# A change to a kernel

A Trainium2 kernel in Tile for eight cores. Each change is traced through the code before it is run; then its result is given, and at the end why.

## The inputs

From the reference program:

~~~python
D_MODEL = 1024
BATCH = 1
SEQ = 512
DEPTH = 1
SB_HEADS = 8
SB_HEAD_DIM = 64
SB_WIDTH = SB_HEADS * SB_HEAD_DIM
SB_BLOCK = 128
POOL_WINDOWS = (2, 4, 8, 16)
POOL_GROUPS = 4
POOL_GROUP_DIM = 64
POOL_WIDTH = POOL_GROUPS * POOL_GROUP_DIM
GM_GROUPS = 4
GM_GROUP_DIM = 64
GM_WIDTH = GM_GROUPS * GM_GROUP_DIM
GM_CHUNK = 128
N_BRANCH = 3
D_FF = 4 * D_MODEL
RMS_EPS = 1e-6
IN_SIZES = (SB_WIDTH, SB_WIDTH, SB_WIDTH, POOL_WIDTH, GM_WIDTH, GM_WIDTH, N_BRANCH * D_MODEL)
D_IN = sum(IN_SIZES)
IN_SPLITS = tuple(int(s) for s in np.cumsum(IN_SIZES)[:-1])
kernel_name = "hybrid_stickbreak_pool_gmlp_block"
_drawn_inputs = setup_float32
def setup_float32(seed: int = 0) -> dict:
    key = jax.random.key(0)
    ks = jax.random.split(key, 18)
    def nrm(k, shape, scale):
        return jax.random.normal(k, shape, jnp.float32) * scale
    def gain(k, shape):
        return 1.0 + 0.05 * jax.random.normal(k, shape, jnp.float32)
    return {
        "x": nrm(ks[0], (BATCH, SEQ, D_MODEL), 1.0),
        "w_in": nrm(ks[1], (DEPTH, D_MODEL, D_IN), D_MODEL ** -0.5),
        "w_pool": nrm(ks[2], (DEPTH, POOL_GROUPS, POOL_GROUP_DIM, POOL_GROUP_DIM), POOL_GROUP_DIM ** -0.5),
        "pool_scale": gain(ks[3], (DEPTH, POOL_WIDTH)),
        "gm_gain": gain(ks[4], (DEPTH, GM_WIDTH)),
        "w_spatial": nrm(ks[5], (DEPTH, GM_GROUPS, GM_CHUNK, GM_CHUNK), GM_CHUNK ** -0.5),
        "b_spatial": gain(ks[6], (DEPTH, GM_GROUPS, GM_CHUNK)),
        "w_br_sb": nrm(ks[7], (DEPTH, SB_WIDTH, D_MODEL), SB_WIDTH ** -0.5),
        "w_br_pool": nrm(ks[8], (DEPTH, POOL_WIDTH, D_MODEL), POOL_WIDTH ** -0.5),
        "w_br_gm": nrm(ks[9], (DEPTH, GM_WIDTH, D_MODEL), GM_WIDTH ** -0.5),
        "w_out": nrm(ks[10], (DEPTH, D_MODEL, D_MODEL), D_MODEL ** -0.5),
        "g_mix_pre": gain(ks[11], (DEPTH, D_MODEL)),
        "g_mix_post": gain(ks[12], (DEPTH, D_MODEL)),
        "g_ff_pre": gain(ks[13], (DEPTH, D_MODEL)),
        "g_ff_post": gain(ks[14], (DEPTH, D_MODEL)),
        "w_ff_in": nrm(ks[15], (DEPTH, D_MODEL, D_FF), D_MODEL ** -0.5),
        "w_ff_out": nrm(ks[16], (DEPTH, D_FF, D_MODEL), D_FF ** -0.5),
    }
def setup_float32(seed=0):
    import zlib
    import numpy as np
    out = dict(_drawn_inputs(seed))
    spreads = {}
    factors = {'gm_gain': 4.758, 'b_spatial': 3.078}
    for name, (base, spread) in spreads.items():
        noise = np.random.default_rng([zlib.crc32(name.encode()), seed]).standard_normal(out[name].shape)
        drawn = base * np.exp(spread * noise) if base else spread * noise
        out[name] = __import__('jax').numpy.asarray(drawn.astype(out[name].dtype))
    for name, factor in factors.items():
        out[name] = (out[name] * factor).astype(out[name].dtype)
    return out
def setup_inputs():
    return {k: jnp.asarray(v).astype(jnp.bfloat16) for k, v in setup_float32(0).items()}
~~~

## The kernel

This version passes the check below.

~~~python
import numpy as np
import ml_dtypes
from concourse import mybir, bass
from concourse import replica_groups as rg
BF = mybir.dt.bfloat16
F32 = mybir.dt.float32
AF = mybir.ActivationFunctionType
OP = mybir.AluOpType
ET = mybir.EngineType
GROUPS = [list(range(8))]
EPS = 1e-6
S8 = ("core_a", "core_b", "hbm")
LNSET = "natural_log_exp_and_others"
GESET = "gelu_apprx_tanh_and_others"
def input_shard_spec():
    return {
        "x": (None, S8, None),
        "w_spatial": (None, None, "hbm", None),
        "b_spatial": (None, None, "hbm"),
        "w_br_sb": (None, None, S8),
        "w_br_pool": (None, None, S8),
        "w_br_gm": (None, None, S8),
        "w_out": (None, S8, None),
        "w_ff_in": (None, None, S8),
        "w_ff_out": (None, S8, None),
    }
def pool_bands():
    b = np.zeros((2, 80, 4, 64), np.float32)
    for v in range(2):
        for g in range(4):
            w = 2 ** (g + 1)
            for t in range(64):
                n = min(t + 1, w) if v == 0 else w
                b[v, t + 17 - w:t + 17, g, t] = 1.0 / n
                b[v, t + 16, g, t] -= 1.0
    return b.astype(ml_dtypes.bfloat16)
def kernel(tc, ins, outs):
    nc = tc.nc
    with tc.sbuf_pool(name="sb", bufs=1) as sb, tc.psum_pool(name="ps", bufs=1) as pp:
        with tc.manual_schedule(engines={ET.PE, ET.Activation, ET.DVE, ET.SP}):
            body(tc, nc, ins, outs[0], sb, pp)
def body(tc, nc, ins, out, sb, pp):
    V, A, G, T, SP = nc.vector, nc.scalar, nc.gpsimd, nc.tensor, nc.sync
    def bank(i, shape, dt=F32):
        return pp.tile(shape, dt, tag=f"b{i}", name=f"b{i}")
    def st(shape, dt, name):
        return sb.tile(shape, dt, name=name)
    def mm(out, lhsT, rhs, start, stop):
        return T.matmul(out, lhsT, rhs, start=start, stop=stop, skip_group_check=True)
    def after(load, dep):
        tc.add_manual_dep(load.ins, dep.ins.name, mybir.DependencyInfo(mybir.DependencyClass.Sync, mybir.DependencyReason.DATA), reason="order")
    def gather(dst, src, pat, stream, **kw):
        with tc.collective(replica_groups=GROUPS, shared_outs=[dst], sems=1, stream=stream) as cc:
            inc = cc.remote_dma_broadcast_einops(dst, src, remote_sem=cc.sems[0], **pat, **kw)
            cc.wait_inc(cc.sems[0], inc, acquire=[dst])
        return cc.last_trigger
    gr1 = st([8, 128], BF, "gr1")
    A.dma_start(out=gr1[:], in_=ins["g_mix_pre"][0].rearrange("(k p) -> k p", p=128))
    A.preload_act_table_set(LNSET)
    xs = st([64, 1024], BF, "xs")
    SP.dma_start(out=xs[:], in_=ins["x"][0])
    wr = ins["w_in"][0].rearrange("(k p) n -> p k n", p=128)
    wqk = st([128, 8, 128], BF, "wqk")
    wv = st([128, 8, 64], BF, "wv")
    wuv = st([128, 8, 512], BF, "wuv")
    SP.dma_start(out=wuv[:, 0:4], in_=wr[:, 0:4, 1792:2304])
    SP.dma_start(out=wuv[:, 4:8], in_=wr[:, 4:8, 1792:2304])
    pid = nc.partition_id()
    SP.dma_start(out=wqk[:, :, 0:64], in_=wr[:, :, bass.ds(pid * 64, 64)])
    SP.dma_start(out=wqk[:, :, 64:128], in_=wr[:, :, bass.ds(pid * 64 + 512, 64)])
    gr = st([20, 128], BF, "gr")
    for i, nm in enumerate(("g_mix_post", "g_ff_pre")):
        SP.dma_start(out=gr[8 * i:8 * i + 8], in_=ins[nm][0].rearrange("(k p) -> k p", p=128))
    for i, nm in enumerate(("pool_scale", "gm_gain")):
        SP.dma_start(out=gr[16 + 2 * i:18 + 2 * i], in_=ins[nm][0].rearrange("(k p) -> k p", p=128))
    wsp = st([64, 4, 128], BF, "wsp")
    bd = st([128, 2, 128], BF, "bd")
    bb = st([128, 2, 64], BF, "bb")
    ident = st([128, 128], BF, "ident")
    dum = st([128, 512], BF, "dum")
    V.memset(dum[:], 0.0)
    pdum = bank(4, [128, 512])
    def dummies(n, b=None):
        p = pdum if b is None else bank(b, [128, 512])
        for i in range(n):
            mm(p[:], dum[:, 0:128], dum[:], True, True)
    G.memset(ident[:], 0.0)
    G.affine_select(out=ident[:], in_=ident[:], compare_op=OP.not_equal, fill=1.0, base=0, pattern=[[-1, 128]], channel_multiplier=1)
    epst = st([128, 1], F32, "epst")
    V.memset(epst[:], 4 * EPS)
    negm = st([128, 128], BF, "negm")
    G.memset(negm[:], 0.0)
    G.affine_select(out=negm[:], in_=negm[:], compare_op=OP.is_gt, fill=-1e30, base=0, pattern=[[1, 128]], channel_multiplier=-1)
    negu = st([128, 128], BF, "negu")
    G.memset(negu[:], -1.0)
    G.affine_select(out=negu[:], in_=negu[:], compare_op=OP.is_ge, fill=0.0, base=0, pattern=[[-1, 128]], channel_multiplier=1)
    causal = st([64, 192], BF, "causal")
    G.memset(causal[:], 1.0)
    G.affine_select(out=causal[:], in_=causal[:], compare_op=OP.is_ge, fill=0.0, base=-64, pattern=[[1, 192]], channel_multiplier=-1)
    nones = st([128, 128], BF, "nones")
    V.memset(nones[:], -1.0)
    ones = st([128, 128], BF, "ones")
    V.memset(ones[:], 1.0)
    hT = st([128, 8, 528], BF, "hT")
    V.memset(hT[:, :, 0:16], 0.0)
    qT = st([128, 512], BF, "qT")
    kT = st([128, 512], BF, "kT")
    vz = st([128, 4, 128], BF, "vz")
    ss2 = st([64, 2], F32, "ss2")
    scr = st([64, 1024], BF, "scr")
    A.activation(scr[:, 0:512], xs[:, 0:512], AF.Square, accum_out=ss2[:, 0:1])
    V.scalar_tensor_tensor(out=scr[:, 512:1024], in0=xs[:, 512:1024], scalar=1.0 / 1024, in1=xs[:, 512:1024], op0=OP.mult, op1=OP.mult, accum_out=ss2[:, 1:2])
    pg1 = bank(1, [128, 8], BF)
    dummies(3)
    T.transpose(pg1[:], gr1[:], ident[0:8, 0:8])
    g1 = st([128, 8], F32, "g1")
    V.tensor_scalar(out=ss2[:, 1:2], in0=ss2[:, 1:2], scalar1=EPS, scalar2=None, op0=OP.add)
    eps1 = st([64, 1], F32, "eps1")
    V.memset(eps1[:], EPS)
    rsx = st([64, 1], F32, "rsx")
    A.activation(rsx[:], ss2[:, 0:1], AF.Ln, bias=ss2[:, 1:2], scale=1.0 / 1024)
    A.activation(rsx[:], rsx[:], AF.Exp, scale=-0.5)
    A.preload_act_table_set(GESET)
    pw = bank(6, [64, 2, 4, 64], BF)
    V.tensor_copy(g1[:], pg1[:])
    dg = st([64, 64], BF, "dg")
    V.tensor_scalar(out=dg[:], in0=ident[0:64, 0:64], scalar1=rsx[:], scalar2=None, op0=OP.mult)
    px = [bank(b, [128, 4, 64]) for b in (0, 7)]
    for k in range(8):
        mm(px[k // 4][:, k % 4], xs[:, 128 * k:128 * k + 128], dg[:], True, True)
    dummies(1)
    hsr = st([128, 8, 64], BF, "hsr")
    for c in range(4):
        s = slice(2 * c, 2 * c + 2)
        ev1 = V.tensor_tensor(hsr[:, s], px[c // 2][:, 2 * (c % 2):2 * (c % 2) + 2], g1[:, s].unsqueeze(2).to_broadcast([128, 2, 64]), OP.mult)
        trig = gather(hT[:, s, 16:528], hsr[:, s], dict(repeat="R p k f -> S p k (R f)"), f"h{c}")
    ev = st([128, 2, 8, 256], BF, "ev")
    V.memset(qT[64:128], 0.0)
    V.memset(kT[64:128], 0.0)
    V.memset(bd[:], 0.0)
    V.memset(vz[:], 0.0)
    wp = st([128, 8, 256], BF, "wp")
    after(SP.dma_start(out=wv[:], in_=wr[:, :, bass.ds(pid * 64 + 1024, 64)]), ev1)
    SP.dma_start(out=wsp[:], in_=ins["w_spatial"][0].rearrange("g t p -> t g p"))
    SP.dma_start(out=wp[:], in_=wr[:, :, 1536:1792])
    for h in range(2):
        SP.dma_start(out=bb[64 * h:64 * h + 64],
                     in_=ins["b_spatial"][0].rearrange("(t h) s -> h t s", h=2)[h].partition_broadcast(64))
        SP.dma_start(out=bd[64 * h:64 * h + 64, :, 64 * h:64 * h + 64],
                     in_=ins["w_pool"][0].rearrange("(t h) c d -> h c t d", h=2)[h])
    pband = st([80, 4, 64], BF, "pband")
    bands = nc.inline_tensor(pool_bands())
    SP.dma_start(out=pband[:], in_=bands[bass.ds((pid + 7) // 8, 1)].rearrange("v s g t -> s (v g) t"))
    wg = st([128, 3, 8, 128], BF, "wg")
    hp = st([128, 8, 80], BF, "hp")
    with tc.issue_after(trig.ins):
        G.tensor_copy(hp[:, :, 16:80], hsr[:])
    puv = bank(2, [128, 128 + 256])
    pu, pvv = puv[:, 0:128], puv[0:64, 128:384]
    mm(pu[:, 0:64], wuv[:, 0, 0:128], hsr[:, 0], True, False)
    for k in range(8):
        mm(pvv, hsr[:, k], wuv[:, k, 256:512], False, k == 7)
    for k in range(8):
        for t in range(2):
            if k or t:
                mm(pu[:, 64 * t:64 * t + 64], wuv[:, k, 128 * t:128 * t + 128], hsr[:, k], False, k == 7)
    pgv = bank(5, [128, 20], BF)
    T.transpose(pgv[:], gr[:], ident[0:20, 0:20])
    pxo = bank(1, [128, 8, 64], BF)
    for k in range(8):
        T.transpose(pxo[:, k], xs[:, 128 * k:128 * k + 128], ident[0:64, 0:64])
    gu = st([128, 128], F32, "gu")
    gvv = st([64, 256], F32, "gvv")
    A.activation(gvv[:], pvv, AF.Gelu_apprx_tanh)
    A.activation(gu[:], pu, AF.Gelu_apprx_tanh)
    A.preload_act_table_set(LNSET)
    sv = st([64, 1], F32, "sv")
    scv = st([64, 256], F32, "scv")
    V.scalar_tensor_tensor(out=scv[:], in0=gvv[:], scalar=1.0, in1=gvv[:], op0=OP.mult, op1=OP.mult, accum_out=sv[:])
    rsv = st([64, 1], F32, "rsv")
    A.activation(rsv[:], sv[:], AF.Ln, bias=eps1[:], scale=1.0 / 256)
    A.activation(rsv[:], rsv[:], AF.Exp, scale=-0.5)
    pq = [bank(7, [128, 256]), bank(0, [128, 256])]
    order = [(k, i) for k in range(6) for i in (1, 0)] + [(6, 1), (7, 1), (6, 0), (7, 0)]
    for k, i in order:
        mm(pq[i][:], wqk[:, k], hT[:, k, 16 + 256 * i:272 + 256 * i], k == 0, k == 7)
    A.activation(qT[0:64, 256:512], pq[1][0:64], AF.Copy, scale=0.125)
    V.tensor_copy(kT[0:64, 256:512], pq[1][64:128])
    A.activation(qT[0:64, 0:256], pq[0][0:64], AF.Copy, scale=0.125)
    kev = V.tensor_copy(kT[0:64, 0:256], pq[0][64:128])
    vn = st([64, 256], BF, "vn")
    vop = V.tensor_scalar(out=vn[:], in0=gvv[:], scalar1=rsv[:], scalar2=None, op0=OP.mult)
    vall = st([64, 8, 256], BF, "vall")
    gather(vall[:], vn[:], dict(repeat="R p f -> S p R f"), "vn")
    V.tensor_copy(hp[:, :, 0:16], hT[:, :, bass.ds(pid * 64, 16)])
    vch = st([64, 2, 256], BF, "vch")
    after(SP.dma_start(out=wg[:, 2], in_=wr[:, :, bass.ds(pid * 128 + 2304 + 2048, 128)]), vop)
    gvec = st([128, 20], F32, "gvec")
    V.tensor_copy(gvec[:], pgv[:])
    gpost, g2, psc, gmgain = gvec[:, 0:8], gvec[:, 8:16], gvec[:, 16:18], gvec[:, 18:20]
    xo = st([128, 8, 64], BF, "xo")
    V.tensor_copy(xo[:], pxo[:])
    gpg2 = st([128, 8], F32, "gpg2")
    V.tensor_tensor(gpg2[:], gpost, g2, OP.mult)
    xg2 = st([128, 8, 64], F32, "xg2")
    G.tensor_tensor(xg2[:], xo[:], g2.unsqueeze(2).to_broadcast([128, 8, 64]), OP.mult)
    G.tensor_copy(vch[:], vall[:, bass.ds((pid // 2) * 2, 2)])
    units = {0: [(2, 256, 512, 0), (3, 384, 512, 256)],
             1: [(1, 256, 512, 0), (0, 256, 512, 256)],
             2: [(0, 0, 256, 0), (1, 128, 256, 256)]}
    width = {0: 384, 1: 512, 2: 384}
    z = {}
    E = st([128, 3, 512], F32, "E")
    L = st([128, 3, 512], BF, "L")
    at = st([128, 3, 512], BF, "at")
    for b in range(3):
        z[b] = bank(3 + b, [128, width[b]])
        first = True
        for (j, t0, t1, o) in units[b]:
            mm(z[b][:, o:o + t1 - t0], kT[:, 128 * j:128 * j + 128], qT[:, t0:t1], first, False)
            first = False
            if t0 <= 128 * j < t1:
                oo = o + 128 * j - t0
                mm(z[b][:, oo:oo + 128], ident[:], negm[:], False, False)
    def softplus(b):
        w = width[b]
        A.activation(E[:, b, 0:w], z[b][:], AF.Exp)
        A.activation(E[:, b, 0:w], E[:, b, 0:w], AF.Ln, bias=1.0)
        return V.scalar_tensor_tensor(out=L[:, b, 0:w], in0=E[:, b, 0:w], scalar=44.0, in1=z[b][:], op0=OP.min, op1=OP.max)
    def prob(b):
        A.activation(at[:, b, 0:width[b]], z[b][:], AF.Exp)
    wvp = bank(1, [128, 4, 64])
    for n in range(4):
        for k in range(8):
            mm(wvp[:, n], hT[:, k, 16 + 128 * n:144 + 128 * n], wv[:, k], n == 0 and k == 0, k == 7)
    wst = st([64, 2, 4, 64], BF, "wst")
    softplus(0)
    V.tensor_copy(vz[:, :, 0:64], wvp[:])
    after(SP.dma_start(out=wg[:, 0], in_=wr[:, :, bass.ds(pid * 128 + 2304, 128)]), kev)
    SP.dma_start(out=wg[:, 1], in_=wr[:, :, bass.ds(pid * 128 + 2304 + 1024, 128)])
    mm(z[0][:, 256:384], negu[:], L[:, 0, 256:384], False, True)
    mm(z[0][:, 128:256], nones[:], L[:, 0, 256:384], False, False)
    mm(z[0][:, 0:256], negu[:], L[:, 0, 0:256], False, True)
    for m in range(2):
        for g in range(4):
            T.transpose(pw[:, m, g], wsp[:, g, 64 * m:64 * m + 64], ident[0:64, 0:64])
    softplus(1)
    for m in range(2):
        V.tensor_tensor(wst[:, m], pw[:, m], causal[:, bass.ds((pid % 2) * 64 + 64 - 64 * m, 64)].unsqueeze(1).to_broadcast([64, 4, 64]), OP.mult)
    softplus(2)
    prob(0)
    ppl = bank(0, [80, 256])
    def pproj(k0, k1):
        for k in range(k0, k1):
            mm(ppl[:], hp[:, k], wp[:, k], k == 0, k == 7)
    pproj(0, 4)
    for (o, own) in ((0, False), (256, True)):
        mm(z[1][:, o + 128:o + 256], nones[:], L[:, 0, 256:384], False, False)
        mm(z[1][:, o:o + 256], nones[:], L[:, 0, 0:256], False, False)
        if own:
            mm(z[1][:, o:o + 256], nones[:], L[:, 1, 0:256], False, False)
        mm(z[1][:, o:o + 256], negu[:], L[:, 1, o:o + 256], False, True)
    prob(1)
    pproj(4, 8)
    pmx = bank(2, [128, 2, 64])
    for g in range(4):
        q = slice(64 * (g % 2), 64 * (g % 2) + 64)
        for m in range(2):
            mm(pmx[q, g // 2], vch[:, m, 64 * g:64 * g + 64], wst[:, m, g], g < 2 and m == 0, m == 1)
    gm_ = st([128, 2, 64], F32, "gm_")
    gmt = st([128, 2, 64], BF, "gmt")
    V.tensor_tensor(gm_[:], pmx[:], gmgain.unsqueeze(2).to_broadcast([128, 2, 64]), OP.mult)
    V.tensor_tensor(gm_[:], gm_[:], bb[:], OP.add)
    V.tensor_tensor(gmt[:].rearrange("p t f -> p (t f)"), gm_[:].rearrange("p t f -> p (t f)"), gu[:], OP.mult)
    opg = st([128, 4, 512], BF, "opg")
    gather(opg[:, 2:4], gmt[:], dict(repeat="R p t f -> S p t (R f)"), "gm")
    P = st([80, 256], BF, "P")
    pmb = st([128, 2, 64], BF, "pmb")
    mm(z[2][:, 256:384], negu[:], L[:, 2, 256:384], False, True)
    mm(z[2][:, 128:256], nones[:], L[:, 2, 256:384], False, False)
    mm(z[2][:, 0:256], negu[:], L[:, 2, 0:256], False, True)
    prob(2)
    A.preload_act_table_set(GESET)
    def halves(ap):
        return ap.rearrange("p k (r h f) -> p k h r f", h=2, f=32)
    hTv = halves(hT[:, :, 16:528])
    th = st([128, 2, 3, 256], BF, "th")
    sg = st([128, 3, 256], F32, "sg")
    mg = st([128, 2, 3, 256], BF, "mg")
    mT = st([128, 2, 256], BF, "mT")
    pg, br = {}, {}
    def gate(hf, b, bk, ks=(0, 8)):
        if ks[0] == 0:
            pg[hf, b] = bank(bk, [128, 8, 32])
        for k in range(*ks):
            mm(pg[hf, b][:], wg[:, b, k], hTv[:, k, hf], k == 0, k == 7)
        if ks[1] == 8:
            p = pg[hf, b][:].rearrange("p r f -> p (r f)")
            if hf == 0:
                A.activation(th[:, hf, b], p, AF.Tanh, scale=0.5)
            else:
                A.activation(sg[:, b], p, AF.Exp, scale=-1.0)
    def sigmoid(b, part=None):
        if part != 1:
            A.activation(sg[:, b], sg[:, b], AF.Ln, bias=1.0)
        if part != 0:
            A.activation(th[:, 1, b], sg[:, b], AF.Exp, scale=-1.0)
    po = bank(1, [128, 512])
    oT = st([64, 512], BF, "oT")
    osb = st([128, 4, 512], BF, "osb")
    pat_o = dict(repeat="R (p c) f -> S (R p) c f", sizes={"c": 4})
    mm(po[:, 256:512], vz[:, 2], at[:, 0, 0:256], True, False)
    mm(po[:, 384:512], vz[:, 3], at[:, 0, 256:384], False, False)
    mm(po[:, 256:512], vz[:, 1], at[:, 1, 0:256], False, False)
    mm(po[:, 256:512], vz[:, 0], at[:, 1, 256:512], False, True)
    oev0 = V.tensor_copy(oT[:, 256:512], po[0:64, 256:512])
    V.tensor_copy(P[:], ppl[:])
    gather(osb[:, :, 256:512], oT[:, 256:512], pat_o, "oa")
    gate(0, 2, 6, (0, 4))
    mm(po[:, 0:256], vz[:, 0], at[:, 2, 0:256], False, False)
    mm(po[:, 128:256], vz[:, 1], at[:, 2, 256:384], False, True)
    oev = V.tensor_copy(oT[:, 0:256], po[0:64, 0:256])
    gather(osb[:, :, 0:256], oT[:, 0:256], pat_o, "ob")
    pwin = bank(2, [128, 2, 64])
    for g in range(4):
        mm(pwin[64 * (g % 2):64 * (g % 2) + 64, g // 2], P[:, 64 * g:64 * g + 64], pband[:, g], g < 2, True)
    V.tensor_copy(pmb[:], pwin[:])
    gate(0, 2, 6, (4, 8))
    pl = bank(2, [128, 2, 64])
    for t in range(2):
        mm(pl[:, t], bd[:, t], pmb[:, t], t == 0, True)
    plm = st([128, 2, 64], BF, "plm")
    ple = V.tensor_tensor(plm[:], pl[:], psc.unsqueeze(2).to_broadcast([128, 2, 64]), OP.mult)
    gather(opg[:, 0:2], plm[:], dict(repeat="R p t f -> S p t (R f)"), "pl")
    wbs = st([128, 4, 128], BF, "wbs")
    wbp = st([128, 4, 128], BF, "wbp")
    wo = st([128, 1024], BF, "wo")
    gfb = st([128, 256], BF, "gfb")
    SP.dma_start(out=wbp[:, 2:4], in_=ins["w_br_gm"][0].rearrange("(t p) n -> p t n", p=128))
    after(SP.dma_start(out=wbs[:], in_=ins["w_br_sb"][0].rearrange("(P c) n -> P c n", c=4)), oev0)
    after(SP.dma_start(out=wbp[:, 0:2], in_=ins["w_br_pool"][0].rearrange("(t p) n -> p t n", p=128)), oev)
    SP.dma_start(out=wo[:], in_=ins["w_out"][0])
    gfsrc = ins["g_ff_post"][0].rearrange("(q c) -> q c", q=4)
    SP.dma_start(out=gfb[:], in_=gfsrc.partition_broadcast(32))
    w1 = st([128, 8, 512], BF, "w1")
    w2 = st([128, 4, 1024], BF, "w2")
    w1r = ins["w_ff_in"][0].rearrange("(k p) n -> p k n", p=128)
    w2r = ins["w_ff_out"][0].rearrange("(m p) n -> p m n", p=128)
    def load_w1(ks, dep):
        for k in ks:
            ld = SP.dma_start(out=w1[:, 2 * k:2 * k + 2], in_=w1r[:, 2 * k:2 * k + 2])
            if k == ks[0]:
                after(ld, dep)
    def load_w2(ks, dep=None):
        for k in ks:
            ld = SP.dma_start(out=w2[:, k], in_=w2r[:, k])
            if dep is not None and k == ks[0]:
                after(ld, dep)
    load_w1((0, 1), ple)
    quad = st([128, 128], F32, "quad")
    qtab = nc.inline_tensor(np.kron(np.eye(32), np.ones((4, 4))).astype(np.float32))
    SP.dma_start(out=quad[:], in_=qtab[:])
    osv, opv = halves(osb[:]), halves(opg[:])
    def branch(hf, b, bk):
        br[hf, b] = bank(bk, [128, 8, 32])
        nk = 4 if b == 0 else 2
        for k in range(nk):
            lhs = wbs[:, k] if b == 0 else wbp[:, 2 * (b - 1) + k]
            rhs = osv[:, k, hf] if b == 0 else opv[:, 2 * (b - 1) + k, hf]
            mm(br[hf, b][:], lhs, rhs, k == 0, k == nk - 1)
    def gating(hf, b):
        V.scalar_tensor_tensor(out=mg[:, hf, b], in0=th[:, hf, b], scalar=1.0 if hf == 0 else 2.0, in1=br[hf, b][:].rearrange("p r f -> p (r f)"),
                               op0=OP.add if hf == 0 else OP.mult, op1=OP.mult)
    def merge(hf):
        gating(hf, 2)
        gating(hf, 0)
        V.tensor_tensor(mg[:, hf, 2], mg[:, hf, 2], mg[:, hf, 0], OP.add)
        gating(hf, 1)
        V.tensor_tensor(mT[:, hf], mg[:, hf, 1], mg[:, hf, 2], OP.add)
    yo = st([128, 2, 8, 256], BF, "yo")
    ry = st([128, 2, 8, 8, 32], BF, "ry")
    a2a = dict(rearrange="R p n (S f) -> S p R n f")
    sq = st([128, 2, 8, 32], BF, "sq")
    yg = st([128, 2, 8, 32], F32, "yg")
    ygg = st([128, 2, 8, 32], F32, "ygg")
    rs = st([128, 2, 32], F32, "rs")
    hs = st([128, 2, 8, 32], BF, "hs")
    h2 = st([128, 2, 8, 256], BF, "h2")
    py, pss = {}, {}
    def yproj(hf, banks):
        for i in range(4):
            pn = bank(banks[i], [128, 2, 256])
            for n in (2 * i, 2 * i + 1):
                mm(pn[:, n % 2], wo[:, 128 * n:128 * n + 128], mT[:, hf], n % 2 == 0, True)
            ns = slice(2 * i, 2 * i + 2)
            if i % 2 == 0:
                A.activation(yo[:, hf, ns], pn[:], AF.Copy)
            else:
                e = V.tensor_copy(yo[:, hf, ns], pn[:])
            gather(ry[:, hf, :, ns], yo[:, hf, ns], a2a, f"y{hf}{i}")
        return e
    def ysum(hf, i, bk, cs=(0, 1)):
        if cs[0] == 0:
            py[hf, i] = bank(bk, [128, 4, 32])
        for c in cs:
            for r in range(8):
                mm(py[hf, i][:, 2 * c:2 * c + 2], ident[:], ry[:, hf, r, 4 * i + 2 * c:4 * i + 2 * c + 2], c == 0 and r == 0, r == 7)
        if cs[-1] == 0:
            return
        h = slice(4 * i, 4 * i + 4)
        A.activation(sq[:, hf, h], py[hf, i][:], AF.Square)
        V.tensor_tensor(ygg[:, hf, h], py[hf, i][:], gpg2[:, h].unsqueeze(2).to_broadcast([128, 4, 32]), OP.mult)
    yt = st([128, 4, 8, 32], BF, "yt")
    yt2 = st([128, 2, 8, 32], BF, "yt2")
    ys = st([128, 8, 32], F32, "ys")
    def ysum_v(hf, i):
        h = slice(4 * i, 4 * i + 4)
        V.tensor_tensor(yt[:, :, h], ry[:, hf, 0:4, h], ry[:, hf, 4:8, h], OP.add)
        V.tensor_tensor(yt2[:, :, h], yt[:, 0:2, h], yt[:, 2:4, h], OP.add)
        V.tensor_tensor(ys[:, h], yt2[:, 0, h], yt2[:, 1, h], OP.add)
        py[hf, i] = ys[:, h]
        A.activation(sq[:, hf, h], py[hf, i], AF.Square)
        V.tensor_tensor(ygg[:, hf, h], py[hf, i], gpg2[:, h].unsqueeze(2).to_broadcast([128, 4, 32]), OP.mult)
    def ystat(hf, bk):
        pss[hf] = bank(bk, [128, 32])
        for n in range(8):
            mm(pss[hf][:], ones[:], sq[:, hf, n], n == 0, n == 7)
        A.activation(rs[:, hf], pss[hf][:], AF.Ln, bias=epst[:], scale=1.0 / 1024)
        A.activation(rs[:, hf], rs[:, hf], AF.Exp, scale=-0.5)
    def hidden(hf):
        f = slice(32 * hf, 32 * hf + 32)
        rsb = rs[:, hf].unsqueeze(1).to_broadcast([128, 4, 32])
        hh = [slice(0, 4), slice(4, 8)]
        for s in hh:
            V.tensor_tensor(ygg[:, hf, s], ygg[:, hf, s], rsb, OP.mult)
        for c, s in enumerate(hh):
            V.tensor_tensor(hs[:, hf, s], ygg[:, hf, s], xg2[:, s, f], OP.add)
            gather(h2[:, hf, s], hs[:, hf, s], dict(repeat="R p k f -> S p k (R f)"), f"d{hf}{c}")
    x2 = st([128, 2, 2, 32, 4], BF, "x2")
    x2n = st([128, 2, 256], BF, "x2n")
    s2 = st([128, 2], F32, "s2")
    ev2 = st([128, 2], F32, "ev2")
    v2 = st([128, 2], F32, "v2")
    scr2 = st([128, 256], F32, "scr2")
    def residual(hf):
        f = slice(32 * hf, 32 * hf + 32)
        rsb = rs[:, hf].unsqueeze(1).to_broadcast([128, 8, 32])
        for i in range(2):
            h = slice(4 * i, 4 * i + 4)
            V.tensor_tensor(yg[:, hf, h], py[hf, i][:] if hf == 0 else py[hf, i], gpost[:, h].unsqueeze(2).to_broadcast([128, 4, 32]), OP.mult)
        V.tensor_tensor(yg[:, hf], yg[:, hf], rsb, OP.mult)
        V.tensor_tensor(x2[:, hf].rearrange("p j f q -> p q j f"), yg[:, hf].rearrange("p (q j) f -> p q j f", j=2), xo[:, :, f].rearrange("p (q j) f -> p q j f", j=2), OP.add)
    def xnat(hf, bk):
        px2 = bank(bk, [128, 2, 128], BF)
        for j in range(2):
            T.transpose(px2[:, j], x2[:, hf, j].rearrange("p f q -> p (f q)"), ident[:])
        V.tensor_copy(x2n[:, hf], px2[:].rearrange("p j f -> p (j f)"))
    hid = st([128, 2, 4, 256], BF, "hid")
    rl = st([128, 2, 4, 256], BF, "rl")
    ph = {}
    def ff1(hf, b, hooks=()):
        ph[hf] = [bank(i, [128, 2, 256]) for i in b]
        order = [(k, m) for k in range(4) for m in range(4)] + [(k, m) for mp in range(2) for k in range(4, 8) for m in (2 * mp, 2 * mp + 1)]
        hooks = dict(hooks)
        for i, (k, m) in enumerate(order):
            mm(ph[hf][m // 2][:, m % 2], w1[:, k, 128 * m:128 * m + 128], h2[:, hf, k], k == 0 and m % 2 == 0, k == 7)
            if i + 1 in hooks:
                hooks[i + 1]()
    def relu(hf, i):
        A.activation(rl[:, hf, 2 * i:2 * i + 2], ph[hf][i][:], AF.Relu)
        V.tensor_tensor(hid[:, hf, 2 * i:2 * i + 2], rl[:, hf, 2 * i:2 * i + 2], rl[:, hf, 2 * i:2 * i + 2], OP.mult)
    gate(0, 0, 7)
    branch(0, 2, 3)
    gate(0, 1, 0, (0, 4))
    branch(0, 0, 4)
    gate(0, 1, 0, (4, 8))
    A.preload_act_table_set(LNSET)
    branch(0, 1, 5)
    merge(0)
    gate(1, 2, 1, (0, 6))
    dep = yproj(0, (2, 6, 7, 0))
    load_w1((2, 3), dep)
    load_w2((0, 1))
    gate(1, 2, 1, (6, 8))
    sigmoid(2)
    gate(1, 0, 3, (0, 6))
    ysum(0, 0, 4, (0,))
    gate(1, 0, 3, (6, 8))
    ysum(0, 0, 4, (1,))
    branch(1, 2, 1)
    ysum(0, 1, 2)
    sigmoid(0)
    branch(1, 0, 7)
    gating(1, 2)
    ystat(0, 0)
    gate(1, 1, 5)
    gating(1, 0)
    G.tensor_tensor(mg[:, 1, 2], mg[:, 1, 2], mg[:, 1, 0], OP.add)
    hidden(0)
    branch(1, 1, 6)
    dummies(3, 0)
    sigmoid(1)
    gating(1, 1)
    V.tensor_tensor(mT[:, 1], mg[:, 1, 1], mg[:, 1, 2], OP.add)
    def hook0():
        dep = yproj(1, (3, 5, 1, 6))
        load_w2((2, 3), dep)
        residual(0)
    def hook1():
        ysum_v(1, 0)
        ysum_v(1, 1)
    ff1(0, (7, 0), ((8, hook0), (20, hook1), (24, lambda: relu(0, 0)), (32, lambda: ystat(1, 1))))
    hidden(1)
    spid = SP.partition_id()
    relu(0, 1)
    yp0 = st([128, 2, 8, 32, 4], BF, "yp0")
    yp1 = st([128, 2, 2, 8, 16, 4], BF, "yp1")
    rec0 = st([128, 2, 8, 128], BF, "rec0")
    rec1 = st([128, 2, 2, 8, 64], BF, "rec1")
    pf = {}
    sf = st([128, 2, 2], F32, "sf")
    fg = st([128, 2, 2, 128], F32, "fg")
    ff = st([128, 2], F32, "ff")
    e2e = dict(rearrange="R p (S x) -> S p R x")
    def collect(hf, sl):
        own, others = ev[sl, hf, 0], ev[sl, hf, 1:8]
        with tc.collective(replica_groups=GROUPS, shared_outs=[others], sems=1, stream=f"f{hf}{sl.start}") as cc:
            for arm in tc.SwitchCoreId([ET.Pool]):
                rank = arm.logical % 8
                node = arm.node_id_4
                def phys(r):
                    return rg.logical_to_physical_core_id(arm.logical - rank + r, node)
                if rank:
                    peer = rg.CoreAddress.from_physical(phys(0))
                    cc.remote_dma(ev[sl, hf, rank], own, remote_sem=cc.sems[0], pid=peer.pnc, routing_id=peer.rid,
                                  dma_engine_mask=rg.get_dma_mask_from_physical(arm.pa.phys, phys(0)))
                else:
                    cc.wait_entry_barrier(synchronizes=[others])
                    total = sum(rg.get_dma_mask_from_physical(phys(r), arm.pa.phys).bit_count() for r in range(1, 8))
                    cc.wait_inc(cc.sems[0], total, acquire=[others])
    ov = out[0].rearrange("(r h s) (q j) -> h (s q) r j", r=8, h=2, q=4)
    ALL = slice(0, 128)
    def evac(eng, dst, pn, f):
        o, i = dst.rearrange("p s f q -> p q s f"), pn[:].rearrange("p q (s f) -> p q s f", f=f)
        if eng is V:
            return V.tensor_copy(o, i)
        else:
            return A.activation(o, i, AF.Copy)
    def ff2a(j, banks, engs):
        pn = [bank(b, [128, 2, 256]) for b in banks]
        order = [(qp, m) for mp in range(2) for qp in range(2) for m in (2 * mp, 2 * mp + 1)] if j == 0 else [(qp, m) for qp in range(2) for m in range(4)]
        for qp, m in order:
            for q in range(2):
                n = 4 * qp + 2 * q + j
                mm(pn[qp][:, q], w2[:, m, 128 * n:128 * n + 128], hid[:, 0, m], m == 0 and q == 0, m == 3)
            if m == 3:
                evac(engs[qp], yp0[:, j, :, :, 2 * qp:2 * qp + 2], pn[qp], 32)
        gather(rec0[:, j], yp0[:, j].rearrange("p s f q -> p (s f q)"), e2e, f"e{j}")
    def ff2b_mm(c, j, pn, b, w, ms):
        for m in ms:
            for q in range(w):
                n = 2 * (b * w + q) + j
                mm(pn[:, q], w2[:, m, 128 * n:128 * n + 128], hid[:, 1, m].rearrange("p (r f) -> p r f", f=32)[:, :, 16 * c:16 * c + 16],
                   m == 0 and q == 0, m == 3)
    def ff2b_send(c, j):
        return gather(rec1[:, c, j], yp1[:, c, j].rearrange("p s f q -> p (s f q)"), e2e, f"e{c}{j}")
    def ff2b(c, j, banks, engs):
        w = 4 // len(banks)
        for b in range(len(banks)):
            pn = bank(banks[b], [128, w, 128])
            ff2b_mm(c, j, pn, b, w, range(4))
            evac(engs[b], yp1[:, c, j, :, :, b * w:b * w + w], pn, 16)
        return ff2b_send(c, j)
    fs1 = st([128, 2, 4, 128], BF, "fs1")
    fs = st([128, 2, 2, 128], BF, "fs")
    def ffpre(j):
        V.tensor_tensor(fs1[:, j], rec0[:, j, 0:4], rec0[:, j, 4:8], OP.add)
        V.tensor_tensor(fs[:, j], fs1[:, j, 0:2], fs1[:, j, 2:4], OP.add)
    def ffsum(hf, j, bk, sl, src, n):
        p = bank(bk, [128, 128])
        for r in range(n):
            mm(p[sl], src[:, r], ident[:], r == 0, r == n - 1)
        A.activation(scr2[sl, 0:128], p[sl], AF.Square, accum_out=sf[sl, hf, j:j + 1])
        V.tensor_tensor(fg[sl, hf, j], p[sl], gfb[sl, 128 * j:128 * j + 128], OP.mult)
    def stat2(hf, bk):
        A.activation(scr2[:], x2n[:, hf], AF.Square, accum_out=s2[:, hf:hf + 1])
        ps2 = bank(bk, [128, 1])
        mm(ps2[:], quad[:], s2[:, hf:hf + 1], True, True)
        h = slice(hf, hf + 1)
        V.tensor_scalar(out=v2[:, h], in0=ps2[:], scalar1=1.0 / 1024, scalar2=EPS, op0=OP.mult, op1=OP.add)
        V.scalar_tensor_tensor(out=ev2[:, h], in0=v2[:, h], scalar=EPS, in1=v2[:, h], op0=OP.mult, op1=OP.mult)
    def final0(hf, sl, bk):
        psf = bank(bk, [128, 1])
        for j in range(2):
            mm(psf[sl], quad[sl, sl], sf[sl, hf, j:j + 1], j == 0, j == 1)
        A.activation(ff[sl, hf:hf + 1], psf[sl], AF.Ln, bias=ev2[sl, hf:hf + 1], scale=1.0 / 1024)
        A.activation(ff[sl, hf:hf + 1], ff[sl, hf:hf + 1], AF.Exp, scale=-0.5)
        V.scalar_tensor_tensor(out=ev[sl, hf, 0], in0=fg[sl, hf].rearrange("p j i -> p (j i)"), scalar=ff[sl, hf:hf + 1], in1=x2n[sl, hf], op0=OP.mult, op1=OP.add)
    def final1(hf, sl, engs, last):
        with tc.issue_after(last.ins):
            collect(hf, sl)
        n = 8 // len(engs)
        with tc.If(spid == 0):
            for i, eng in enumerate(engs):
                eng.dma_start(out=ov[hf, sl, n * i:n * i + n], in_=ev[sl, hf, n * i:n * i + n])
    C0, C1 = slice(0, 64), slice(64, 128)
    ff2a(0, (1, 2), (A, V))
    xnat(0, 6)
    residual(1)
    ff2a(1, (3, 5), (V, A))
    stat2(0, 4)
    ffpre(0)
    def hook2():
        xnat(1, 4)
        ffsum(0, 0, 2, ALL, fs[:, 0], 2)
        ffpre(1)
    def hook3():
        ffsum(0, 1, 6, ALL, fs[:, 1], 2)
    ff1(1, (7, 0), ((16, hook2), (24, lambda: relu(1, 0)), (28, hook3)))
    relu(1, 1)
    pn0, pn1 = bank(3, [128, 4, 128]), bank(5, [128, 4, 128])
    ff2b_mm(0, 0, pn0, 0, 4, (0, 1))
    ff2b_mm(0, 1, pn1, 0, 4, (0, 1))
    final0(0, ALL, 1)
    ff2b_mm(0, 0, pn0, 0, 4, (2, 3))
    evac(V, yp1[:, 0, 0], pn0, 16)
    ff2b_send(0, 0)
    ff2b_mm(0, 1, pn1, 0, 4, (2, 3))
    evac(A, yp1[:, 0, 1], pn1, 16)
    last = ff2b_send(0, 1)
    final1(0, ALL, (SP,), last)
    stat2(1, 4)
    ff2b(1, 0, (0,), (V,))
    last = ff2b(1, 1, (1, 3), (A, V))
    ffsum(1, 0, 4, C0, rec1[:, 0, 0], 8)
    ffsum(1, 1, 6, C0, rec1[:, 0, 1], 8)
    ffsum(1, 0, 2, C1, rec1[:, 1, 0], 8)
    final0(1, C0, 7)
    final1(1, C0, (SP,), last)
    ffsum(1, 1, 5, C1, rec1[:, 1, 1], 8)
    final0(1, C1, 0)
    final1(1, C1, (SP,), last)
~~~

## The check

Each version is built for the chip and then run in the instruction-level simulator with its race detector on. The run must end, and the outputs must be finite and agree with the reference within bounds. A version can fail by a data race, a semaphore race, a deadlock, NaN or inf, wrong values, a read of memory that it has not written, or a refusal by the build. The simulator fills memory that was never written with NaN and refuses most reads of bytes that still belong to an earlier tile. Tile gives a tile its slot at its first write; tiles of one tag take their slots in the order in which the code first writes them, while other ready work may be reordered; a deadlock over slots is found when the kernel is built. The race detector takes semaphore waits and drains, with what follows from them, as order. Queue order serves between TensorE's matmuls and transposes, except in the row-tile case below; on another engine it does not order a compute instruction's write after an earlier compute instruction's read, whatever the distance. It also counts as data races, when nothing orders them, two engines on one PSUM bank and 32-partition quadrant, reads included; two matmuls from different row tiles of one tiling mode into one bank and quadrant; and two Pool instructions in which different Q7 cores both read or both write the same 16 partitions, the cores being counted from each operand's start partition. A wait on an engine's compute instruction covers its earlier compute instructions. Most reads of SBUF or PSUM bytes last written under another tensor's name are refused, padding included.

## Change 1, to the kernel above

~~~diff
--- before.py
+++ after.py
@@ -415,12 +415,11 @@
     ys = st([128, 8, 32], F32, "ys")
     def ysum_v(hf, i):
         h = slice(4 * i, 4 * i + 4)
+        py[hf, i] = ys[:, h]
         V.tensor_tensor(yt[:, :, h], ry[:, hf, 0:4, h], ry[:, hf, 4:8, h], OP.add)
         V.tensor_tensor(yt2[:, :, h], yt[:, 0:2, h], yt[:, 2:4, h], OP.add)
         V.tensor_tensor(ys[:, h], yt2[:, 0, h], yt2[:, 1, h], OP.add)
-        py[hf, i] = ys[:, h]
         A.activation(sq[:, hf, h], py[hf, i], AF.Square)
-        V.tensor_tensor(ygg[:, hf, h], py[hf, i], gpg2[:, h].unsqueeze(2).to_broadcast([128, 4, 32]), OP.mult)
     def ystat(hf, bk):
         pss[hf] = bank(bk, [128, 32])
         for n in range(8):
@@ -428,6 +427,8 @@
         A.activation(rs[:, hf], pss[hf][:], AF.Ln, bias=epst[:], scale=1.0 / 1024)
         A.activation(rs[:, hf], rs[:, hf], AF.Exp, scale=-0.5)
     def hidden(hf):
+        if hf == 1:
+            V.tensor_tensor(ygg[:, 1], ys[:], gpg2[:].unsqueeze(2).to_broadcast([128, 8, 32]), OP.mult)
         f = slice(32 * hf, 32 * hf + 32)
         rsb = rs[:, hf].unsqueeze(1).to_broadcast([128, 4, 32])
         hh = [slice(0, 4), slice(4, 8)]
@@ -467,7 +468,11 @@
             if i + 1 in hooks:
                 hooks[i + 1]()
     def relu(hf, i):
+        relu_a(hf, i)
+        relu_v(hf, i)
+    def relu_a(hf, i):
         A.activation(rl[:, hf, 2 * i:2 * i + 2], ph[hf][i][:], AF.Relu)
+    def relu_v(hf, i):
         V.tensor_tensor(hid[:, hf, 2 * i:2 * i + 2], rl[:, hf, 2 * i:2 * i + 2], rl[:, hf, 2 * i:2 * i + 2], OP.mult)
     gate(0, 0, 7)
     branch(0, 2, 3)
@@ -505,14 +510,13 @@
     def hook0():
         dep = yproj(1, (3, 5, 1, 6))
         load_w2((2, 3), dep)
-        residual(0)
-    def hook1():
-        ysum_v(1, 0)
-        ysum_v(1, 1)
-    ff1(0, (7, 0), ((8, hook0), (20, hook1), (24, lambda: relu(0, 0)), (32, lambda: ystat(1, 1))))
-    hidden(1)
+    ff1(0, (7, 0), ((8, hook0), (24, lambda: relu_a(0, 0))))
     spid = SP.partition_id()
-    relu(0, 1)
+    ysum_v(1, 0)
+    relu_v(0, 0)
+    relu_a(0, 1)
+    ysum_v(1, 1)
+    relu_v(0, 1)
     yp0 = st([128, 2, 8, 32, 4], BF, "yp0")
     yp1 = st([128, 2, 2, 8, 16, 4], BF, "yp1")
     rec0 = st([128, 2, 8, 128], BF, "rec0")
@@ -546,7 +550,7 @@
             return V.tensor_copy(o, i)
         else:
             return A.activation(o, i, AF.Copy)
-    def ff2a(j, banks, engs):
+    def ff2a(j, banks, engs, hook=None):
         pn = [bank(b, [128, 2, 256]) for b in banks]
         order = [(qp, m) for mp in range(2) for qp in range(2) for m in (2 * mp, 2 * mp + 1)] if j == 0 else [(qp, m) for qp in range(2) for m in range(4)]
         for qp, m in order:
@@ -555,6 +559,8 @@
                 mm(pn[qp][:, q], w2[:, m, 128 * n:128 * n + 128], hid[:, 0, m], m == 0 and q == 0, m == 3)
             if m == 3:
                 evac(engs[qp], yp0[:, j, :, :, 2 * qp:2 * qp + 2], pn[qp], 32)
+            if (qp, m) == (1, 1) and hook:
+                hook()
         gather(rec0[:, j], yp0[:, j].rearrange("p s f q -> p (s f q)"), e2e, f"e{j}")
     def ff2b_mm(c, j, pn, b, w, ms):
         for m in ms:
@@ -582,13 +588,13 @@
             mm(p[sl], src[:, r], ident[:], r == 0, r == n - 1)
         A.activation(scr2[sl, 0:128], p[sl], AF.Square, accum_out=sf[sl, hf, j:j + 1])
         V.tensor_tensor(fg[sl, hf, j], p[sl], gfb[sl, 128 * j:128 * j + 128], OP.mult)
-    def stat2(hf, bk):
+    def sq2(hf):
         A.activation(scr2[:], x2n[:, hf], AF.Square, accum_out=s2[:, hf:hf + 1])
-        ps2 = bank(bk, [128, 1])
-        mm(ps2[:], quad[:], s2[:, hf:hf + 1], True, True)
-        h = slice(hf, hf + 1)
-        V.tensor_scalar(out=v2[:, h], in0=ps2[:], scalar1=1.0 / 1024, scalar2=EPS, op0=OP.mult, op1=OP.add)
-        V.scalar_tensor_tensor(out=ev2[:, h], in0=v2[:, h], scalar=EPS, in1=v2[:, h], op0=OP.mult, op1=OP.mult)
+    def stat2(bk):
+        ps2 = bank(bk, [128, 2])
+        mm(ps2[:], quad[:], s2[:], True, True)
+        V.tensor_scalar(out=v2[:], in0=ps2[:], scalar1=1.0 / 1024, scalar2=EPS, op0=OP.mult, op1=OP.add)
+        V.scalar_tensor_tensor(out=ev2[:], in0=v2[:], scalar=EPS, in1=v2[:], op0=OP.mult, op1=OP.mult)
     def final0(hf, sl, bk):
         psf = bank(bk, [128, 1])
         for j in range(2):
@@ -604,32 +610,38 @@
             for i, eng in enumerate(engs):
                 eng.dma_start(out=ov[hf, sl, n * i:n * i + n], in_=ev[sl, hf, n * i:n * i + n])
     C0, C1 = slice(0, 64), slice(64, 128)
-    ff2a(0, (1, 2), (A, V))
-    xnat(0, 6)
-    residual(1)
-    ff2a(1, (3, 5), (V, A))
-    stat2(0, 4)
-    ffpre(0)
+    def hooks():
+        ystat(1, 3)
+        hidden(1)
+    ff2a(0, (1, 2), (A, V), hooks)
+    residual(0)
+    ff2a(1, (6, 5), (A, V))
+    def hook1():
+        xnat(0, 4)
+        ffpre(0)
+        residual(1)
     def hook2():
-        xnat(1, 4)
+        sq2(0)
         ffsum(0, 0, 2, ALL, fs[:, 0], 2)
         ffpre(1)
     def hook3():
-        ffsum(0, 1, 6, ALL, fs[:, 1], 2)
-    ff1(1, (7, 0), ((16, hook2), (24, lambda: relu(1, 0)), (28, hook3)))
+        xnat(1, 4)
+    ff1(1, (7, 0), ((4, hook1), (12, hook2), (20, hook3), (24, lambda: relu(1, 0))))
+    sq2(1)
     relu(1, 1)
     pn0, pn1 = bank(3, [128, 4, 128]), bank(5, [128, 4, 128])
     ff2b_mm(0, 0, pn0, 0, 4, (0, 1))
+    stat2(4)
+    ffsum(0, 1, 6, ALL, fs[:, 1], 2)
     ff2b_mm(0, 1, pn1, 0, 4, (0, 1))
-    final0(0, ALL, 1)
     ff2b_mm(0, 0, pn0, 0, 4, (2, 3))
     evac(V, yp1[:, 0, 0], pn0, 16)
     ff2b_send(0, 0)
+    final0(0, ALL, 1)
     ff2b_mm(0, 1, pn1, 0, 4, (2, 3))
     evac(A, yp1[:, 0, 1], pn1, 16)
     last = ff2b_send(0, 1)
     final1(0, ALL, (SP,), last)
-    stat2(1, 4)
     ff2b(1, 0, (0,), (V,))
     last = ff2b(1, 1, (1, 3), (A, V))
     ffsum(1, 0, 4, C0, rec1[:, 0, 0], 8)
~~~

### Trace

1. The hunks in order.
- `ysum_v`: `py[hf, i] = ys[:, h]` moves up; the `ygg` multiply is removed.
- `hidden`: for `hf == 1`, one multiply `ygg[:, 1] = ys * gpg2`, shape [128, 8, 32].
- `relu` splits into `relu_a` (ScalarE, `rl`) and `relu_v` (VectorE, `hid`).
- `hook0` loses `residual(0)`; `ysum_v(1, *)` and the relus follow `ff1(0, ...)`; `ystat(1)` and `hidden(1)` leave this place.
- `ff2a` gains a hook at `(qp, m) == (1, 1)`.
- `stat2` splits into `sq2(hf)` and one `stat2(bk)` on a [128, 2] tile.
- Tail: `ystat(1, 3)` and `hidden(1)` run in the hook; `residual(0)` follows `ff2a(0)`; `ff2a(1)` takes banks 6, 5; new hook positions 4, 12, 20, 24; `stat2(4)`, `ffsum(0, 1, 6)` and `final0(0)` move.

2. `ygg[:, 1]`. `ys[:, 0:4]` and `ys[:, 4:8]` are written by `ysum_v(1, 0)` and `ysum_v(1, 1)`, both traced before `ff2a(0, ...)`, whose hook calls `hidden(1)`. The product equals the two removed half-products. Both inputs are SBUF fp32 from partition 0. `ry[:, 1]` comes from the gathers of `yproj(1)` in `hook0`, earlier still. All bytes have writers.

3. Relus of half 0. `ff1` order: matmuls 1 to 16 are k 0..3; 17 to 24 finish m 0, 1 (bank 7); 25 to 32 finish m 2, 3 (bank 0). `relu_a(0, 0)` at 24 reads a finished bank 7. `relu_v(0, 0)`, `relu_a(0, 1)`, `relu_v(0, 1)` follow the loop, so `hid[:, 0, 0:4]` is complete before `ff2a(0)`. Both banks are read out before `ff1(1, (7, 0))` writes them again.

4. Hook in `ff2a(0)`. The order for j = 0 is (0,0), (0,1), (1,0), (1,1), (0,2), (0,3), (1,2), (1,3); the hook fires once, after the fourth pair. `ystat(1, 3)` opens a group in bank 3, while the open groups sit in banks 1 and 2. Bank 3 last held a `yproj(1)` tile, evacuated inside `hook0`. `sq[:, 1]` is written by the `ysum_v` calls. The hook itself is sound in its data.

5. The move of `residual(0)`. It reads `py[hf, i][:]` for `hf == 0`. These are PSUM tiles: `ysum(0, 0, 4, (0,))` makes `py[0, 0] = bank(4, ...)`, and `ysum(0, 1, 2)` makes `py[0, 1] = bank(2, ...)`. The pool is `psum_pool(name="ps", bufs=1)` and `bank` sets `tag=f"b{i}"`, so each tag has one slot. A tile holds it until its last accessor is done. In the passing code `residual(0)` ran in `hook0`, well before `ff2a(0, (1, 2), ...)` took tag b2. Now the lines read `ff2a(0, (1, 2), (A, V), hooks)` and then `residual(0)`. Do two b2 tiles live at once?

6. Tag b4 first. After `py[0, 0]`, the next b4 tile is `xnat(0, 4)` in `hook1`, traced after `residual(0)`. `yproj(1, (3, 5, 1, 6))` and `ff1(0, (7, 0))` do not touch it. No overlap there.

7. Tag b2. `ff2a(0)` makes `pn[1] = bank(2, [128, 2, 256])`. Its first write is the matmul at (qp, m) = (1, 0). That write needs the single b2 slot, held by `py[0, 1]`. The release of `py[0, 1]` needs the i = 1 trip of `residual(0)`: `V.tensor_tensor(yg[:, hf, h], py[hf, i][:] ...)` with h = 4:8, which is traced after all of `ff2a(0)`. So the (1, 0) matmul waits on a later-traced VectorE read.

8. Can that read run early? By data alone it needs `py[0, 1]` and `gpost`, both long ready, so a free scheduler could pull it ahead of the (1, 0) matmul. The body runs under `tc.manual_schedule(engines={ET.PE, ET.Activation, ET.DVE, ET.SP})`. The name, the list including DVE and PE, and the hand interleaving by hooks throughout the kernel point to program order being kept on these queues. The Trainium skill, "PSUM — Partial Sum Buffer", states that the VectorE queue is strict FIFO and that matmuls start and complete in program order.

9. The cycle under program order. VectorE instructions traced between the (1, 0) matmul and `residual(0)`:
- `hidden(1)` in the hook. Its `ygg * rsb` needs `rs[:, 1]`, which needs the `ystat(1, 3)` matmuls, queued on TensorE behind the (1, 0) and (1, 1) matmuls.
- `evac(engs[1], ...)` with `engs = (A, V)`: a VectorE copy out of `pn[1]` itself at (1, 3).
Chain: matmul (1, 0) waits on the b2 slot; the slot waits on the `residual(0)` read; that read sits behind the VectorE copy of `pn[1]`; the copy waits on matmul (1, 3), behind (1, 0). The cycle closes, and a deadlock over slots is found when the kernel is built.

10. Among the remaining tiles, by tag. b1: `ff2a(0)` `pn[0]`, then `final0(0, ALL, 1)`, then `ff2b(1, 1)`, each read out before the next. b6: `ff2a(1)`, then `ffsum(0, 1, 6)`. b5: `ff2a(1)`, then `pn1`. b3: `pss[1]`, then `pn0`, then `ff2b(1, 1)`. b4: `xnat(0)`, `xnat(1)`, `stat2`, `ffsum(1, 0, 4)`. b2 later: `ffsum(0, 0, 2)` after the evacuation. None of these overlaps.

11. `ff1(1)` hooks. `hook1` at 4: `xnat(0, 4)` reads `x2[:, 0]` from `residual(0)`; `ffpre(0)` reads `rec0[:, 0]`; `residual(1)` reads `ys` and `rs[:, 1]`. `hook2` at 12: `sq2(0)` reads `x2n[:, 0]`; `ffpre(1)` reads `rec0[:, 1]` from `ff2a(1)`. `hook3` at 20 reads `x2[:, 1]`. The bf16 transposes land in bank 4, away from the open groups in banks 7 and 0. Each read has an earlier writer.

12. `stat2(4)`. `s2[:, 0]` and `s2[:, 1]` are written by `sq2(0)` and `sq2(1)` before it. `quad` [128, 128] fp32 against `s2` [128, 2] fp32 gives [128, 2], within one bank. It clears bits only in bank 4, while `pn0` accumulates in bank 3. `final0(0, ALL, 1)` comes after `stat2(4)` and `ffsum(0, 1, 6)`, so `ev2` and `sf[:, 0, 0:2]` are ready. No SBUF tile is added.

13. Weighing. The one fault found is the overlap of `py[0, 1]` and `pn[1]` on the single slot of tag b2. With program order kept on VectorE and TensorE, it forms a wait cycle found at build, before any run. The open point is the strictness of the manual schedule: if the `residual(0)` read were hoisted, the version would pass, since every other place closes. The forecast is a deadlock over the b2 slot.

Verdict before the run: it deadlocks (chance of passing: 10 in 100).

### Result

The version deadlocked.

~~~text
concourse.bass_interp.DeadlockException: Deadlock detected!
Tile b2_823 (needed by I-828, InstMatmult from kernel.py::49) is waiting for a slot of tag 'b2' (without tag= or offset=, a tile's tag is its name) of pool 'ps' (bufs=1); all of that tag's slots are held by b2_652.
If the tiles on a line above must be live at the same time, raise bufs= for their tag or give some of them another tag.
Core 0, ins I-829, InstMatmult from kernel.py::49 deadlocked waiting for instruction I-828, InstMatmult from kernel.py::49 to start in instruction I-829
[cut]
~~~

## Trying a fix

Steps 7 and 9 found this: b2_823 is `pn[1]` of `ff2a(0, ...)`, and b2_652, by its tag's order, is `py[0, 1]`. I-828 awaits that slot. The tile needs a bank already read out: b7, freed by `relu_a(0, 0)`, keeps `residual(0)` late.

~~~diff
--- before.py
+++ after.py
@@ -614,5 +614,5 @@
         ystat(1, 3)
         hidden(1)
-    ff2a(0, (1, 2), (A, V), hooks)
+    ff2a(0, (1, 7), (A, V), hooks)
     residual(0)
     ff2a(1, (6, 5), (A, V))
~~~

The last reader of `ph[0][0]` in b7 is `relu_a(0, 0)`, before `ff2a(0)`; VectorE copies `pn[1]` out before `ff1(1, (7, 0))` takes b7 again. Tag b2 then passes from `py[0, 1]` to `ffsum(0, 0, 2)`, after `residual(0)`. No tile or byte is added. The remaining risk is a second fault in the reordered tail that the build stop hid; the tags and queues recounted there show none. Chance of passing: 88 in 100.

The patched version passed the check.

The pass confirms that the overlap on tag b2 was the only fault the check objected to; the patched version was not run on a chip. The patch cures the fault: bank 7 is already read out, so no wait cycle forms. It keeps the whole reordering, but `ff1(1, (7, 0))` now also waits for the VectorE copy out of bank 7. Moving `residual(0)` before `ff2a(0, ...)` would be another place to mend; that was not run.

## Why change 1 failed

The message names the rule: tiles of one tag that are live together need more slots than `bufs=1` gives. A slot frees only after its tile's last accessor. In the passing kernel the same banks `(1, 2)` were safe because `residual(0)` ran in `hook0`, before `ff2a(0)` was traced, so its reads waited on nothing that `ff2a(0)` does.

On a chip. The build stops while the instructions are being ordered, so no program exists and nothing reaches a chip.

The trace in hindsight. Steps 5, 7 and 9 decided it, and they hold: the delayed read, the single slot and the VectorE copy that closes the cycle. Step 8 inferred from the name `tc.manual_schedule` and the hand interleaving that program order is kept; the result bears that out for this read, which was not pulled ahead of the blocked matmul. The open point in step 13 is settled the same way. Step 1 puts all the relus after `ff1(0, ...)`, but `relu_a(0, 0)` stays in its hook at 24, as step 3 has it; nothing turned on this.

To carry over. When a change delays the last access of a tile, list every later tile of the same tag that is first written between the old and the new position of that access. If the tag's `bufs` cannot hold them all, and the delayed access waits, through a queue kept in program order or through data, on work that depends on the tile left without a slot, the slot never frees.
